# A change to a kernel

A Trainium2 kernel in raw Bass. Each change is traced through the code before it is run; then its result is given, and at the end why.

## The inputs

From the reference program:

~~~python
D_MODEL = 1024
BATCH = 1
SEQ = 512
DEPTH = 1
HEAD_DIM = 64
N_DIFF_HEADS = 4
DIFF_V_DIM = 2 * HEAD_DIM
N_SB_HEADS = 8
DIFF_QK_WIDTH = N_DIFF_HEADS * 2 * HEAD_DIM
DIFF_V_WIDTH = N_DIFF_HEADS * DIFF_V_DIM
SB_WIDTH = N_SB_HEADS * HEAD_DIM
MIX_WIDTH = DIFF_V_WIDTH + SB_WIDTH
QKV_WIDTH = 2 * DIFF_QK_WIDTH + DIFF_V_WIDTH + 3 * SB_WIDTH
QKV_SPLITS = (DIFF_QK_WIDTH, 2 * DIFF_QK_WIDTH, 2 * DIFF_QK_WIDTH + DIFF_V_WIDTH,
              2 * DIFF_QK_WIDTH + DIFF_V_WIDTH + SB_WIDTH,
              2 * DIFF_QK_WIDTH + DIFF_V_WIDTH + 2 * SB_WIDTH)
D_FF = 2816
CONV_WIDTH = 3
N_BUCKETS = 32
MAX_DISTANCE = 128
Q_BLOCK = 128
RMS_EPS = 1e-6
GRID_W = 64
CTX_LEN = 256
N_Q_HEADS = 8
N_KV_HEADS = 2
GROUP = N_Q_HEADS // N_KV_HEADS
WINDOW = 128
BLOCK = 128
ROPE_THETA = 10000.0
N_FOURIER_GROUPS = 4
FOURIER_GROUP_CH = 128
FOURIER_W = N_FOURIER_GROUPS * FOURIER_GROUP_CH
Q_W = N_Q_HEADS * HEAD_DIM
KV_W = N_KV_HEADS * HEAD_DIM
EPS = 1e-6
NEG = -1e30
def setup_inputs(seed=0):
    out = dict(first_inputs(seed))
    for name, value in second_inputs(seed + 1).items():
        if name != "x":
            out[name + "_2"] = value
    return out
def setup_inputs(seed=0):
    import zlib
    import numpy as np
    out = dict(_drawn_inputs(seed))
    spreads = {}
    factors = {'lambda_q1': 3.856,
     'lambda_k1': 2.799,
     'lambda_q2': 23.482,
     'conv_b': 6.78,
     'ctx_2': 3.563,
     'b_mod_2': 6.204,
     'g_pre1_2': 6.377,
     'g_post1_2': 6.934,
     'g_pre2_2': 4.413,
     'g_post2_2': 6.575,
     'sink_2': 8.0,
     'conv_b_2': 42.199}
    for name, (base, spread) in spreads.items():
        noise = np.random.default_rng([zlib.crc32(name.encode()), seed]).standard_normal(out[name].shape)
        drawn = base * np.exp(spread * noise) if base else spread * noise
        out[name] = __import__('jax').numpy.asarray(drawn.astype(out[name].dtype))
    for name, factor in factors.items():
        out[name] = (out[name] * factor).astype(out[name].dtype)
    return out
~~~

## The kernel

This version passes the check below. Parts that the changes do not touch are left out, as marked.

~~~python
import math
import numpy as np
import concourse.bass as bass
from concourse import mybir
T = 512
D = 1024
NF = 22
EPS = 1e-6
LAM_INIT = 0.2
NEG = -1e30
ZCAP = 320.0
SBNEG = -1e5
# ... lines 13 to 24 left out
_CC = [("ident", 128), ("ones", 128), ("tri", 128), ("blk", 128), ("sbmask", 512), ("mlow", 128), ("mhigh", 128),
       ("perm", 128), ("cc", 128), ("sc", 128)]
CCOL = {}
_at = 0
for _n, _w in _CC:
    CCOL[_n] = (_at, _at + _w)
# ... lines 31 to 33 left out
AHEAD = 5
_FIRST = ["sq0", "sk0", "dq0", "dk0", "sv0", "sv1", "sv2", "sv3", "sq1", "sk1", "dv0", "dv1", "dv2", "dv3", "dq1",
          "dk1", "sq2", "sk2", "dq2", "dk2", "sq3", "sk3", "dq3", "dk3"]
_STREAM = [("w_oa", 4), ("w_ob", 4), ("w_up", 44), ("w_down", 22), ("w_k2", 1), ("w_q2", 3), ("w_v2", 1), ("w_q3", 1), ("w_f2", 4), ("w_g2", 16), ("w_dft", 2),
           ("w_p", 8), ("w_out2", 8), ("w_up2", 44), ("w_down2", 22)]
CH = {n: i for i, n in enumerate(_FIRST)}
_at = len(_FIRST)
for _n, _w in _STREAM:
    CH[_n] = _at
    _at += _w
NCHUNK = _at
def build(nc, a, out):
# ... lines 46 to 49 left out
    for name, size in [("H", 32768), ("A", 49152), ("M", 32768), ("X", 16384), ("W", 40960), ("P", 12288),
# ... lines 51 to 54 left out
    def at(name, region, off, shape, dt=f32):
        return nc.alloc_sbuf_tensor_at(name, shape, dt, offset=R[region] + off).ap()
# ... lines 57 to 71 left out
    cchi = at("cchi", "A", 47104, [128, 256], f32r)
    cclo = at("cclo", "A", 48128, [128, 256], f32r)
    identb = at("identb", "K", kk + 4096, [128, 128], bf16)
    mlowb = at("mlowb", "K", kk + 4352, [128, 128], bf16)
    mhighb = at("mhighb", "K", kk + 4608, [128, 128], bf16)
# ... lines 77 to 92 left out
    G_a, G_b, G_c, G_d, G_r, G_s = (at(n, "G", 2048 * i, [128, T])
                                    for i, n in enumerate(("G_a", "G_b", "G_c", "G_d", "G_r", "G_s")))
    G_abcd = (G_a, G_b, G_c, G_d)
    onehot = at("onehot", "M", 0, [33, 640])
    tbl = at("tbl", "M", 2560, [33, 4, 128])
    onehotr = at("onehotr", "E", 0, [33, 640], f32r)
    tblhi = at("tblhi", "E", 2560, [33, 4, 128], f32r)
    tbllo = at("tbllo", "A", 40960, [33, 4, 128], f32r)
    brow = at("brow", "M", 4608, [128, 4, 640])
    VS = at("VS", "A", 0, [128, 4, T])
    VD = at("VD", "A", 8192, [128, 4, T])
    QK = {f"{n}{j}": at(f"{n}_{j}", "A", 16384 + 4096 * i + 2048 * j, [128, T])
          for i, n in enumerate(("sq", "sk", "dq", "dk")) for j in range(2)}
    BW = at("BW", "A", 32768, [128, 4, 512])
    DL = [at(f"DL{i}", "A", 40960 + 4096 * i, [128, 2, 512]) for i in range(2)]
# ... lines 108 to 110 left out
    r1 = at("r1", "E", 6144, [128, T])
    macc4 = at("macc4", "E", 0, [128, 4, 512])
    mix_at = {4: ("M", 0, 2048), 5: ("M", 4096, 6144), 0: ("M", 8192, 10240), 6: ("M", 12288, 14336),
              1: ("M", 16384, 18432), 2: ("M", 20480, 22528), 7: ("A", 16384, 20480), 3: ("A", 24576, 28672)}
    MIX = {k: (at(f"mix{k}hi", r, hi, [128, T], f32r), at(f"mix{k}lo", r, lo, [128, T], f32r))
           for k, (r, hi, lo) in mix_at.items()}
    Z = [at(f"Z{i}", "M", 24576 + 4096 * i, [128, 2, T]) for i in range(2)]
    L0 = at("L0", "X", 0, [128, 2, 512])
    L1 = at("L1", "X", 4096, [128, 2, 384])
    L2 = at("L2", "X", 7168, [128, 2, 256])
    L3 = [at(f"L3{i}", "X", 9216 + 1024 * i, [128, 2, 128]) for i in range(2)]
    lhi = [at("L0hi", "G", 0, [128, 2, 512], f32r), at("L1hi", "G", 4096, [128, 2, 384], f32r),
           at("L2hi", "G", 7168, [128, 2, 256], f32r),
           [at(f"L3{i}hi", "G", 9216 + 1024 * i, [128, 2, 128], f32r) for i in range(2)]]
    llo = [at("L0lo", "X", 0, [128, 2, 512], f32r), at("L1lo", "X", 4096, [128, 2, 384], f32r),
           at("L2lo", "X", 7168, [128, 2, 256], f32r),
           [at(f"L3{i}lo", "X", 9216 + 1024 * i, [128, 2, 128], f32r) for i in range(2)]]
    trir = at("trir", "G", 11264, [128, 128], f32r)
    onesr = at("onesr", "G", 11776, [128, 128], f32r)
    sbr = at("sbr", "X", 11264, [128, T])
    sbt = at("sbt", "X", 13312, [128, T])
    Y_A = at("Y_A", "A", 0, [128, 8, T])
    Y_M = at("Y_M", "M", 0, [128, 8, T])
    PART_O = at("PART_O", "H", 0, [128, 8, T])
    ACTV = at("ACTV", "A", 0, [128, NF, T])
    C = [at(f"C{i}", "M", 2048 * i, [128, T]) for i in range(4)]
    sacc = at("sacc", "M", 6144, [128, T])
    d_at = [("M", 8192), ("M", 12288), ("H", 0), ("H", 4096)]
    Dhi = [at(f"Dhi{i}", *d_at[i], [128, T], f32r) for i in range(4)]
    Dlo = [at(f"Dlo{i}", d_at[i][0], d_at[i][1] + 2048, [128, T], f32r) for i in range(4)]
    Xc = at("Xc", "M", 8192, [128, 8, 256])
    HChi = at("HChi", "M", 16384, [128, 8, 256], f32r)
    HClo = at("HClo", "M", 24576, [128, 8, 256], f32r)
    sq_m = [at(f"sq_m{i}", "M", 2048 * i, [128, T]) for i in range(15)]
    n_v = [[G_a, G_b, sq_m[3]], [G_a, G_b, sq_m[14]]]
    N_PE = 6
    v_pe = [sq_m[8 + c][:, 0:256] for c in range(N_PE)]
    sq_p = [G_s, G_b, G_a, G_c, G_d, sq_m[0], sq_m[1], sq_m[2]]
    sq_s = [at(f"sq_s{i}", "A", 32768 + 2048 * i, [128, T]) for i in range(8)]
# ... lines 150 to 160 stand in the diff
    Ft = at("Ft", "A", 14336, [128, 4, T])
    Fs = at("Fs", "A", 22528, [128, 4, T])
    dftlo = [at(f"dftlo{i}", "P", 4096 * i, [128, 1024], f32r) for i in range(2)]
    AThi = at("AThi", "A", 30720, [128, 4, T], f32r)
# ... lines 165 to 171 stand in the diff
    PB = [[at("PB00", "E", 0, [128, 640]), at("PB01", "E", 2560, [128, 640])],
          [at("PB10", "E", 5120, [128, 640]), at("PB11", "K", kk + 1024, [128, 640])]]
    PT2 = at("PT2", "G", 0, [128, 2, 2, 640])
    ABhi = at("ABhi", "H", 0, [128, 4, 4, 256], f32r)
    ABlo = at("ABlo", "H", 16384, [128, 4, 4, 256], f32r)
    FOhi = at("FOhi", "A", 14336, [128, 4, T], f32r)
    FOlo = at("FOlo", "A", 22528, [128, 4, T], f32r)
    MGhi = at("MGhi", "H", 0, [128, 8, T], f32r)
    MGlo = at("MGlo", "H", 16384, [128, 8, T], f32r)
    mt = [(at("mt0", "G", 3072, [128, T]), at("mt1", "G", 5120, [128, T])),
          (at("mt2", "G", 7168, [128, T]), at("mt3", "G", 9216, [128, T]))]
    PS = nc.alloc_psum_tensor("PS", [128, 8, T], f32).ap()
    class Events(dict):
        def __missing__(self, name):
            self[name] = nc.alloc_semaphore(name)
            return self[name]
    q = Events()
    RS = {n: i + 1 for i, n in enumerate(("x", "p0a", "p0b", "s", "ctx", "p1a", "n0a", "p1b", "n0b", "p2a", "p2b", "n1a", "n1b",
                                          "p3a", "p3b"))}
    STAT = {n: i + 1 for i, n in enumerate(("x", "p0a", "p0b", "s", "p1a", "p1b", "p2a", "p2b", "p3a", "p3b"))}
    HALF = {"a": slice(0, 256), "b": slice(256, 512)}
    FULL = slice(0, T)
    SQ_BANK = {(0, "a"): 6, (0, "b"): 4, (1, "a"): 6, (1, "b"): 6}
    DN_ORDER = (6, 7, 0, 1, 2, 3, 4, 5)
    PY = {0: 0, 1: 10, 2: 25, 3: 35}
    SQ = {0: 0, 1: 10, 2: 26, 3: 36}
    PA = {0: 0, 1: 9, 2: 23, 3: 32}
    XN = {0: 0, 1: 16, 2: 32, 3: 48}
    def nth(h):
        return 8 if h == "b" else 0
    def source(i):
        if i < len(_FIRST):
            return a["w_" + _FIRST[i][:2]][int(_FIRST[i][2])]
        name = [n for n, _ in _STREAM if CH[n] <= i][-1]
        n = i - CH[name]
        if name == "w_p":
            return a["w_pf" if n % 2 else "w_pa"][n // 2]
        if name in ("w_k2", "w_v2"):
            return a["w_kv2"][int(name == "w_v2")]
        if name == "w_q3":
# ... lines 212 to 223 left out
    def load_to(e, state, n):
        while state[0] < min(n, NCHUNK):
            i = state[0]
            if i >= NS:
                e.wait_ge(q["w_done"], i - NS + 1)
            if CH["w_oa"] <= i < CH["w_up"]:
                dst, src = raw[i % NS].rearrange("p (o c) -> p o c", o=2), source_o(i)
                e.dma_start(dst[:, :, 0:384], src[0]).then_inc(q[f"raw_o{i % NS}"], 16)
                e.dma_start(dst[:, :, 384:512], src[1]).then_inc(q[f"raw{i % NS}"], 16)
                state[0] += 1
                continue
            if i < 4:
                e.dma_start(raw[i][:, 512:1024], source(i)[:, 512:1024]).then_inc(q[f"raw{i}"], 16)
                state[0] += 1
                continue
            e.dma_start(raw[i % NS], source(i)).then_inc(q[f"raw{i % NS}"], 16)
            state[0] += 1
# ... lines 241 to 290 left out
    def products(e, o, lhs, rhs, first, last, own=False):
# ... lines 292 to 318 left out
    QK_NTH = {n: i + 1 for i, n in enumerate(["sq0", "sk0", "dq0", "dk0"] + [n for n in UNITS if n[1] != "v"])}
    V_NTH = {n: i + 1 for i, n in enumerate([n for n in UNITS if n[1] == "v"])}
# ... lines 321 to 323 left out
    for t, n in enumerate(HALVES):
        for p, m in enumerate(((n + 1) // 2, n // 2)):
# ... lines 326 to 340 left out
    O_PRIOR = [max([p for p in range(o) if O_BANK[p] == b], default=None) for o, b in enumerate(O_BANK)]
# ... lines 342 to 366 left out
    HN = {h: n for n, h in enumerate(HEADS)}
    def a_geom(p):
        qb, j = p // 4, p % 4
        k0, k1 = max(qb - 1, 0), min(qb + 1, 3)
        return qb, j, k0, k1 - k0 + 1
# ... lines 372 to 378 left out
    def sync_program(e):
        ld = [0]
        def const(name, dst, lo, hi):
            e.dma_start(dst, a["consts"][:, lo:hi]).then_inc(q["l_ones" if name == "ones" else "l_masks"], 16)
# ... lines 383 to 385 left out
            e.dma_start(raw[i][:, 0:512], source(i)[:, 0:512]).then_inc(q[f"raw_o{i}"], 16)
        for i in range(1, 4):
            e.dma_start(X[:, 2 * i:2 * i + 2, :], a["x"][:, 2 * i:2 * i + 2, :]).then_inc(q[f"l_x{i}"], 16)
            load_to(e, ld, i)
        load_to(e, ld, 4)
        e.dma_start(vec[:, ng:NV], a["vec"][:, ng:NV]).then_inc(q["l_vec"], 16)
        const("ones", ones, *CCOL["ones"])
        e.dma_start(onehot, a["onehot"]).then_inc(q["l_onehot"], 16)
        load_to(e, ld, 5)
        const("ident", ident, *CCOL["ident"])
        const("tri", tri, *CCOL["tri"])
        const("blk", blk, *CCOL["blk"])
        const("sbmask", sbmask, *CCOL["sbmask"])
        mod_load(e, 0)
        mod_load(e, 1)
        load_to(e, ld, 4 + NS)
        e.wait_ge(q["brow"], 5)
        e.dma_start(a["scratch"], brow).then_inc(q["l_brow"], 16)
        mod_load(e, 2)
        mod_load(e, 3)
        e.wait_ge(q["l_brow"], 16)
        win = bass.AP(tensor=a["scratch"].tensor, offset=127, ap=[[4 * 640 - 1, 128], [640, 4], [1, 512]])
        e.dma_start(BW, win).then_inc(q["l_brow"], 16)
        for t in range(len(HALVES)):
            load_to(e, ld, LEFT[t] + NS)
            for n in range(4, 16):
                if T_MOD_AT[n - 2] == t:
                    mod_load(e, n)
        load_to(e, ld, CH["w_oa"] + 1 + NS)
        e.wait_ge(q["sb_tri"], 16)
        e.wait_ge(q["mix"], HN["sb", 3] + 1)
        e.dma_start(X, a["x"]).then_inc(q["l_xback"], 16)
        load_to(e, ld, CH["w_up"] + NS)
        e.wait_ge(q["w_done"], CH["w_up"])
        e.dma_start(Xc, a["ctx"]).then_inc(q["l_xback"], 16)
        mod_load(e, 16)
        mod_load(e, 17)
        load_to(e, ld, CH["w_down"] + NS)
# ... lines 424 to 432 stand in the diff
        e.wait_ge(q["n_lo"], 16)
        e.dma_start(ropeC, a["rope"][:, 0, :]).then_inc(q["l_rope"], 16)
        e.dma_start(ropeS, a["rope"][:, 1, :]).then_inc(q["l_rope"], 16)
        load_to(e, ld, CH["w_p"] + NS)
        e.wait_ge(q["w_done"], CH["w_p"])
        mod_load(e, 40)
        mod_load(e, 41)
        for o, ns in enumerate(((42, 43), (44,), (45, 46), (47,))):
            load_to(e, ld, CH["w_out2"] + o + NS)
            for n in ns:
                mod_load(e, n)
        load_to(e, ld, NCHUNK)
        for c in range(0, 8, 2):
            e.wait_ge(q["x_new"], XN[3] + c + 2)
            e.dma_start(out[:, c:c + 2, HALF["a"]], X[:, c:c + 2, HALF["a"]]).then_inc(q["l_out"], 16)
        for c in (0, 2, 6, 4):
            if c < N_PE:
                e.wait_ge(q["x_out"], c + 2)
            else:
                e.wait_ge(q["x_new"], XN[3] + 8 + c - N_PE + 2)
            e.dma_start(out[:, c:c + 2, HALF["b"]], X[:, c:c + 2, HALF["b"]]).then_inc(q["l_out"], 16)
        e.wait_ge(q["l_out"], 128)
        e.nop().then_inc(q["end"], 1)
    def tensor_program(e):
        def acc_columns(g, bank, at):
            e.wait_ge(q["mod_acc"], MOD_OPS[4 * g + 4])
            for n in range(4):
                for v in range(mod_vectors(g)):
                    last = e.matmul(PS[:, bank, at + 2 * n + v:at + 2 * n + v + 128], mod_sum(g, v)[:, 128 * n:128 * n + 128],
                                    ones, start=True, stop=True)
            last.then_inc(q["mcol"], 1)
        e.wait_ge(q["warm"], 1)
        for _ in range(5):
            e.matmul(PS[:, 7, 0:384], G_r[:, 0:128], G_r[:, 0:384], start=True, stop=True)
        for k in range(0, 4, 2):
            for j in range(4):
                if k == 0:
                    e.wait_ge(q["w_lo_first"], j + 1)
# ... lines 471 to 568 left out
        def d_scores(s):
            h, qb = d_geom(s)
            n = 128 * (qb + 1)
# ... lines 572 to 574 left out
            for m in range(2):
                p = slice(64 * m, 64 * m + 64)
                last = e.matmul(PS[:, b + m, 0:n], QK[f"dq{h % 2}"][p, 128 * qb:128 * qb + 128],
# ... lines 578 to 587 left out
        def d_values(s):
            h, qb = d_geom(s)
# ... lines 590 to 593 left out
            elif qb == 3:
                e.wait_ge(q["head_v"], HN["d", h - 1] + 1)
            for i in range(qb + 1):
                last = e.matmul(PS[:, 5, 128 * qb:128 * qb + 128], VD[:, i, 128 * h:128 * h + 128],
                                DT[:, 128 * i:128 * i + 128], start=i == 0, stop=i == qb)
# ... lines 599 to 741 left out
        def down(layer, i0, bank_free):
# ... lines 743 to 751 left out
            for h in "ab":
                for i, o in enumerate(DN_ORDER):
# ... lines 754 to 776 left out
        def group_half_a(layer, cs, sq):
            for k in range(8):
                e.wait_ge(q["n_lo"], 16 * layer + k + 1)
                for j, c in enumerate(cs):
# ... lines 781 to 783 left out
                             k == 7)
                if k == 5:
                    e.wait_ge(q["r_ln"], RS[f"p{layer + 1}b"])
                if layer == 0 and k in (5, 6):
                    squares_sum(layer, "b", 2 * k - 10, sq)
                    squares_sum(layer, "b", 2 * k - 9, sq)
                if layer == 1 and k == 5:
                    for c in range(8):
                        squares_sum(layer, "b", c, sq)
            if layer == 0:
                for c in range(4, 8):
                    squares_sum(layer, "b", c, sq)
        def group_half_b(layer, cs):
            for k in range(5):
                e.wait_ge(q["n_lo"], 16 * layer + 8 + k + 1)
                for j, c in enumerate(cs):
                    products(e, PS[:, j, HALF["b"]], wtile(c, k), (Hhi[:, k, HALF["b"]], Hlo[:, k, HALF["b"]]), k == 0,
                             False)
            for j, c in enumerate(cs):
                for k in range(5, 8):
                    if j == 0:
                        e.wait_ge(q["n_lo"], 16 * layer + 8 + k + 1)
                    last = products(e, PS[:, j, HALF["b"]], wtile(c, k), (Hhi[:, k, HALF["b"]], Hlo[:, k, HALF["b"]]),
                                    False, k == 7)
                last.then_inc(q["w_done"], 1)
        cK, cV = CH["w_k2"], CH["w_v2"]
        e.wait_ge(q["p_y"], PY[1] + 9)
        acc_columns(4, 7, 0)
        acc_columns(5, 7, 8)
        e.wait_ge(q["r_ln"], RS["p1a"])
        for c in range(8):
            squares_sum(0, "a", c, sq_a)
        for g in range(6, 10):
            acc_columns(g, 7, 8 * (g - 4))
        cs = [cK, CH["w_q2"], CH["w_q2"] + 1, CH["w_q2"] + 2]
        e.wait_ge(q["r_ln"], RS["n0a"])
        e.wait_ge(q["p_y"], PY[1] + 15)
        post_stat(PA[1] + 14, 4, HALF["b"])
# ... lines 822 to 835 stand in the diff
                last = e.transpose(PS[:, 4, 128 * i:128 * i + 128], VT[:, 128 * i:128 * i + 128], ident)
            last.then_inc(q["v2_mm"], 1)
# ... lines 838 to 849 stand in the diff
            if i == 0:
                if n == 0:
                    e.wait_ge(q["mod"], 5)
                elif n <= 4:
                    e.wait_ge(q["f_fold"], 2 * n)
                else:
                    e.wait_ge(q["g_ev"], n - 4)
            chunk_product(e, CH["w_f2"] + n, hx, 7, range(4 * i, 4 * i + 4))
            half[0] += 1
# ... lines 859 to 865 stand in the diff
                e.wait_ge(q["v2_ev"], 3)
            else:
                e.wait_ge(q["a_e"], 3 * (p - 1) + 2)
# ... lines 869 to 886 stand in the diff
            e.wait_ge(q["a_n"], 2 * p + 2)
# ... lines 888 to 894 stand in the diff
                for i in range(n):
                    o = 640 * h + 128 * i
                    last = e.transpose(tp[:, o:o + 128], PB[p % 2][h][:, 128 * i:128 * i + 128], ident)
            last.then_inc(q["a_tr"], 1)
        def a_values(v):
            qb, j, k0, nl = a_geom(2 * v)
# ... lines 901 to 915 stand in the diff
            if t % 2 and t >= 3:
# ... lines 917 to 924 stand in the diff
                fill()
        e.wait_ge(q["bm_cc"], 4)
        for n in range(16):
            g, st = n // 4, n % 4
            if n < 4:
                e.wait_ge(q["a_e"], 47)
            else:
                e.wait_ge(q["ab_lo"], n - 3)
            e.wait_ge(q["f_lo"], g + 1)
            products(e, PS[:, n % 4, 0:256], (Fhi[:, g, 128 * st:128 * st + 128], Flo[:, g, 128 * st:128 * st + 128]),
                     (cchi, cclo), True, True).then_inc(q["ab_mm"], 1)
        for c in range(2):
            e.wait_ge(q["w_lo"], CH["w_dft"] + c + 1)
        for g in range(4):
            if g < 2:
                e.wait_ge(q["a_pt"], 16)
            else:
                e.wait_ge(q["fo_lo"], g - 1)
            for r in range(2):
                for i in range(4):
                    trig, s = i // 2, i % 2
                    st = 2 * r + s
                    e.wait_ge(q["ab_lo"], 4 * g + st + 1)
                    x = (ABhi[:, g, st, 128 * trig:128 * trig + 128], ABlo[:, g, st, 128 * trig:128 * trig + 128])
                    w = (parity_first(whi[(CH["w_dft"] + trig) % NS])[:, s, r, :], parity_first(dftlo[trig])[:, s, r, :])
                    last = products(e, PS[:, 4 + g % 2, 256 * r:256 * r + 256], x, w, i == 0, i == 3)
                    if g == 3 and r and s:
                        last.then_inc(q["w_done"], 1)
            if g < 3:
                last.then_inc(q["fo_mm"], 1)
        for o in range(8):
            b, h = 2 * (o % 3), o % 2
            ca, cf = CH["w_p"] + o // 2 * 2, CH["w_p"] + o // 2 * 2 + 1
            if o < 3:
                e.wait_ge(*[(q["ab_lo"], 14), (q["ab_lo"], 16), (q["fo_lo"], 4)][o])
            else:
                e.wait_ge(q["mg_ab"], 2 * (o - 2))
            e.wait_ge(q["a_olo"], 8)
# ... lines 963 to 1032 left out
    def scalar_program(e):
        hs = [0]
        def split_to(n):
            hi_to(e, hs, n)
# ... lines 1037 to 1200 left out
        for n, (o, h) in enumerate(O_LAST):
            cols = HALF[h] if h else FULL
            if h != "b":
                split_to(CH["w_ob"] + min(o // 2, 2) + AHEAD)
# ... lines 1205 to 1259 left out
        for n in range(2 * NF):
            if n in (0, 1):
                split_to(CH["w_up"] + n + 7)
            elif n >= 4:
                split_to(CH["w_up"] + n + AHEAD)
# ... lines 1265 to 1274 left out
        def down(layer, i0):
            ln_exp(e)
            prep_hi(layer, i0, 2)
            for f in range(NF - 2):
                if f + 3 < NF:
                    prep_hi(layer, i0, f + 3)
                split_to(i0 + f + AHEAD)
            split_to(i0 + NF - 2 + AHEAD)
            post = 2 * layer + 1
            for h in "ab":
                for i, o in enumerate(DN_ORDER):
# ... lines 1286 to 1319 left out
        split_to(CH["w_q3"])
# ... lines 1321 to 1326 left out
        act(KC, PS[:, 6, 256:512], ACT.Copy, "kvc_ev")
        e.wait_ge(q["kvc_mm"], 2)
        act(VCt, PS[:, 5, 0:256], ACT.Copy, "kvc_ev")
        e.wait_ge(q["w_done"], CH["w_k2"] + 1)
        act(K2, PS[:, 0, :], ACT.Copy, "qk2_ev")
        for j in range(3):
            e.wait_ge(q["w_done"], CH["w_q2"] + j + 1)
            act(Q2[:, j, :], PS[:, 1 + j, :], ACT.Copy, "qk2_ev")
        split_to(CH["w_f2"])
        e.wait_ge(q["w_done"], CH["w_q3"])
        act(VT, PS[:, 4, :], ACT.Copy, "v2_ev")
        split_to(CH["w_q3"] + AHEAD)
        e.wait_ge(q["w_done"], CH["w_f2"])
        act(Q2[:, 3, :], PS[:, 6, :], ACT.Copy, "qk2_ev")
        e.wait_ge(q["v2_mm"], 1)
        act(V2, PS[:, 4, :].rearrange("p (a b) -> p a b", a=4), ACT.Copy, "v2_ev")
        e.wait_ge(q["v2_mm"], 2)
        act(VC, PS[:, 0, 0:256].rearrange("p (a b) -> p a b", a=2), ACT.Copy, "v2_ev")
        half = [0]
        def fill():
# ... lines 1347 to 1349 left out
                return
            split_to(CH["w_f2"] + n + AHEAD)
            e.wait_ge(q["w_done"], CH["w_f2"] + n + 1)
            if n < 4:
                act(Ft[:, n, 256:512], PS[:, 7, 256:512], ACT.Copy, "f_t")
            if 1 <= n <= 4:
                e.wait_ge(q["f_fold"], 2 * n)
                act(Fhi[:, n - 1, :], Fs[:, n - 1, :], ACT.Copy, "f_hi")
            if n >= 4:
                if n == 4:
                    e.wait_ge(q["bm_cc"], 3)
                    e.wait_ge(q["rp"], 15)
                if n == 18:
                    e.wait_ge(q["bm_cc"], 4)
                act(GT[:, n - 4, :], PS[:, 7, :], ACT.Copy, "g_ev")
        def a_exps(p):
            n = 128 * (a_geom(p)[3] + 2)
            flat = [PS[:, 2 * h:2 * h + 2, :].rearrange("p a b -> p (a b)") for h in range(2)]
            e.wait_ge(q["a_st"], 5 * p + 3)
            if p >= 2:
                e.wait_ge(q["a_tr"], p - 1)
            for h in range(2):
                act(PB[p % 2][h][:, 0:n], flat[h][:, 0:n], ACT.Exp, "a_e", bias=anm[:, p % 2, h:h + 1],
                    scale=0.125, accum_out=asum[:, p % 2, h:h + 1])
            act(ask[:, p % 2, :], ask[:, p % 2, :], ACT.Exp, "a_e")
        def a_turned(p):
            n = 128 * (a_geom(p)[3] + 2)
            tp = PS[:, 4:7, :].rearrange("p a b -> p (a b)")[:, 0:1280].rearrange("p (a b) -> p a b", a=2)
            e.wait_ge(q["a_tr"], p + 1)
            if p >= 2:
                e.wait_ge(q["a_pv"], p // 2)
            act(PT2[:, :, p % 2, 0:n], tp[:, :, 0:n], ACT.Copy, "a_pt")
        def a_out(v):
            qb, j, k0, nl = a_geom(2 * v)
            e.wait_ge(q["a_pv"], v + 1)
            act(AThi[:, j:j + 2, 128 * qb:128 * qb + 128], PS[:, 6, 256:512].rearrange("p (a b) -> p a b", a=2), ACT.Copy,
                "a_ohi")
        fill()
# ... lines 1388 to 1394 stand in the diff
            if t < 16:
                a_exps(t)
            for _ in range(A_FILL[t][0] if t < 18 else 0):
                fill()
            if 0 <= t - 1 < 16:
                a_turned(t - 1)
            for _ in range(A_FILL[t][1] if t < 18 else 0):
                fill()
        for n in range(16):
            e.wait_ge(q["ab_mm"], n + 1)
            if n == 0:
                e.wait_ge(q["w_done"], CH["w_dft"])
            act(ABhi[:, n // 4, n % 4, :], PS[:, n % 4, 0:256], ACT.Copy, "ab_hi")
        split_to(CH["w_dft"] + AHEAD)
        for g in range(4):
            e.wait_ge(q["fo_mm"], g + 1) if g < 3 else e.wait_ge(q["w_done"], CH["w_p"])
            act(by_parity(FOhi[:, g, :]), PS[:, 4 + g % 2, :].rearrange("p (r m) -> p r m", r=2), ACT.Copy, "fo_hi")
        split_to(CH["w_p"] + AHEAD - 1)
        for o in range(8):
            if o % 2 == 0:
                split_to(CH["w_p"] + o + AHEAD)
            for i in (o, 8 + o):
                e.wait_ge(q["g_ev"], i + 1)
                act(GT[:, i, :], GT[:, i, :], ACT.Sigmoid, "sig")
            if o % 2 and o < 7:
                split_to(CH["w_p"] + o + 1 + AHEAD)
            e.wait_ge(q["mg_v"], o + 1)
            if o == 0:
                e.wait_ge(q["w_done"], CH["w_p"])
            act(MGhi[:, o, :], mt[o % 2][0], ACT.Copy, "mg_hi")
        split_to(CH["w_out2"] + AHEAD)
        for o in range(6):
            if o == 0:
                e.wait_ge(q["mg_lo"], 8)
            split_to(CH["w_out2"] + o + AHEAD)
            e.wait_ge(q["w_done"], CH["w_out2"] + o + 1)
            post_chunk(2, o, o, OUT_BANK[o], FULL, o - 2 if o >= 3 else 0)
        ln_exp(e)
# ... lines 1433 to 1461 left out
        split_to(CH["w_up2"] + 4 + AHEAD - 1)
        for n in range(2 * NF):
            f = n // 2
            if n >= 4:
                split_to(CH["w_up2"] + n + AHEAD)
# ... lines 1467 to 1481 left out
    def vector_program(e):
        ls = [0]
        def split_to(n):
            lo_to(e, ls, n)
        def tt(o, x, y, op, sem):
            return e.tensor_tensor(o, x, y, op).then_inc(q[sem], 1)
# ... lines 1488 to 1493 left out
        def first_lo(i):
            e.wait_ge(q["w_hi_first"], i + 1)
            tt(wlo[i][:, 0:512], raw[i][:, 0:512], whi[i][:, 0:512].bitcast(f32), ALU.subtract, "w_lo_first")
# ... lines 1497 to 1510 left out
        tt(lprod, vc("lam", n=2), vc("lam", 2, n=2), ALU.mult, "setup")
# ... lines 1512 to 1518 left out
        tt(tbllo, tbl, tblhi.bitcast(f32), ALU.subtract, "tbl_lo")
        e.wait_ge(q["setup_act"], 2)
        tt(lamc, lexp[:, 0:1], lexp[:, 1:2], ALU.subtract, "setup")
# ... lines 1522 to 1524 left out
        def qk_out(u):
# ... lines 1526 to 1533 left out
            tt(QK[f"{n[:2]}{j % 2}"], PS[:, bank, :], r1, ALU.mult, "qk_ev")
# ... lines 1535 to 1550 left out
        def sb_log_lo(s):
# ... lines 1552 to 1554 left out
            tt(lo, lbuf(j, kb), hi.bitcast(f32), ALU.subtract, "sb_lo")
# ... lines 1556 to 1560 left out
        def d_logits(s):
            h, qb = d_geom(s)
            n, b, l = 128 * (qb + 1), PAIR["d", s][0], DL[s % 2]
# ... lines 1564 to 1572 left out
        def d_weights(s):
# ... lines 1574 to 1578 left out
            tt(drl[:, g, 0:1], drs[:, g, 1:2], lamc, ALU.mult, "d_ch")
# ... lines 1580 to 1586 left out
        def head_lo(head, v):
            hi, lo = MIX[4 + head[1] if head[0] == "sb" else head[1]]
            e.wait_ge(q["mix_hi"], HN[head] + 1)
            tt(lo, v, hi.bitcast(f32), ALU.subtract, "mix")
# ... lines 1591 to 1610 left out
        def mod_add(g, bank, at):
            v = mod_vectors(g)
            e.wait_ge(q["mcol"], g + 1)
            tt(MOD[:, 4 * g:4 * g + 4, 0:v], PS[:, bank, at:at + 8].rearrange("p (j e) -> p j e", e=2)[:, :, 0:v],
               vc("bmod", 4 * g, n=4).unsqueeze(2).to_broadcast([128, 4, v]), ALU.add, "mod")
        def mod_adds(g, h, bank):
            e.wait_ge(q["mcol"], h)
            tt(MOD[:, 4 * g:4 * h, 0], PS[:, bank, 0:8 * (h - g)].rearrange("p (j e) -> p j e", e=2)[:, :, 0],
# ... lines 1619 to 1666 left out
        def post_sum(layer, n, m, i, cols, sq=None):
# ... lines 1668 to 1670 left out
            tt(G_s[:, cols], G_s[:, cols], (sq or G_abcd[i % 2])[:, cols], ALU.add, "p_acc")
        def residual(layer, h, c, gains, at=None):
# ... lines 1673 to 1678 left out
            tt(v, (Y_M if layer == 2 else Y_A)[:, c, cols], G_r[:, cols], ALU.mult, "p_v")
            e.wait_ge(q["p_v"], n + 1)
            stt(X[:, c, cols], v, gains[:, c:c + 1], X[:, c, cols], ALU.mult, ALU.add, "x_new")
        for n, (o, h) in enumerate(O_LAST):
            cols = HALF[h] if h else FULL
            if h != "b":
                split_to(CH["w_ob"] + min(o // 2, 2) + AHEAD)
# ... lines 1686 to 1689 left out
            tt(Y_A[:, o, cols], PS[:, o % 5, cols], PART_O[:, o, cols], ALU.add, "p_y")
# ... lines 1691 to 1712 left out
        for c in range(1, 8):
# ... lines 1714 to 1717 left out
            tt(sq_s[0], sq_s[0], sq_s[c], ALU.add, "s_acc")
# ... lines 1719 to 1722 left out
        def prep_lo(layer, f):
            e.wait_ge(q["dd_hi"], NF * layer + f + 1)
            tt(Dlo[f % 4], ACTV[:, f, :], Dhi[f % 4].bitcast(f32), ALU.subtract, "dd_lo")
        def up1_second(n):
# ... lines 1727 to 1733 left out
            if is_val:
                e.wait_ge(q["up_g"], f + 1)
                e.wait_ge(q["up_c"], 2 * n + 2)
                tt(ACTV[:, f, :], C[(n - 1) % 4], C[n % 4], ALU.mult, "up_act")
        e.wait_ge(q["r"], RS["s"])
        for n in range(2 * NF):
            if n in (1, 2):
                split_to(CH["w_up"] + n + 6)
            elif n >= 4:
                split_to(CH["w_up"] + n + AHEAD)
# ... lines 1744 to 1748 left out
            tt(G_abcd[n % 2], PS[:, n % 6, :], G_s, ALU.mult, "up_u")
# ... lines 1750 to 1752 left out
        def down(layer, i0):
            prep_lo(layer, 2)
            for f in range(NF - 2):
# ... lines 1756 to 1759 left out
                split_to(i0 + f + AHEAD)
            split_to(i0 + NF - 2 + AHEAD)
            def first_b():
                o = DN_ORDER[0]
                e.wait_ge(q["dn_o"], 15 * layer + 9)
                ts(Y_A[:, o, HALF["b"]], PS[:, o, HALF["b"]], 1.0, 1.0, ALU.mult, ALU.mult, "p_yb")
            for i in range(1, 8):
                post_sum(2 * layer + 1, i, i, i, HALF["a"])
                if layer == 0 and i == 1:
                    first_b()
            if layer:
                first_b()
        def down_sums_b(layer, i0, i1):
            for i in range(i0, i1):
                post_sum(2 * layer + 1, 8 + i, 7 + i, i, HALF["b"], sq_p[i])
        down(0, CH["w_down"])
        def normed(layer, h, gains, shift):
            cols, n = HALF[h], 16 * layer + nth(h)
            e.wait_ge(q["r"], RS[f"n{layer}{h}"])
            for c in range(10):
                if c < 8:
                    if c >= 3:
                        e.wait_ge(q["n_lo"], n + c - 2)
                    elif c == 0:
                        e.wait_ge(q["x_new"], XN[layer + 1] + nth(h) + 8)
                        e.wait_ge(q["gains"], 2 if layer == 0 else 4)
                    stt(n_v[layer][c % 3][:, cols], X[:, c, cols], gains[:, c:c + 1], G_r[:, cols], ALU.mult, ALU.mult, "n_v")
                if c > 1:
                    e.wait_ge(q["n_hi"], n + c - 1)
                    stt(Hlo[:, c - 2, cols], n_v[layer][(c - 2) % 3][:, cols], shift(c - 2), Hhi[:, c - 2, cols].bitcast(f32),
                        ALU.add, ALU.subtract, "n_lo")
        down_sums_b(0, 1, 3)
        for c in range(8):
            residual(1, "a", c, vc("g_post2", n=8))
        down_sums_b(0, 3, 8)
        split_to(CH["w_v2"])
        normed(0, "a", G1, lambda c: MOD[:, c, 0:1])
        for c in range(8):
# ... lines 1798 to 1826 stand in the diff
            tt(Fs[:, n, 0:256], PS[:, 7, 0:256], Ft[:, n, 256:512], ALU.add, "f_fold")
            tt(Fs[:, n, 256:512], PS[:, 7, 0:256], Ft[:, n, 256:512], ALU.subtract, "f_fold")
        def fill():
            n, i = half[0] // 2, half[0] % 2
            half[0] += 1
            if i == 0:
                return
            if 0 < n < 4:
                fold(n)
            split_to(CH["w_f2"] + n + AHEAD)
            if 2 <= n <= 5:
                e.wait_ge(q["f_hi"], n - 1)
                tt(Flo[:, n - 2, :], Fs[:, n - 2, :], Fhi[:, n - 2, :].bitcast(f32), ALU.subtract, "f_lo")
        def a_stats(p):
            qb, j, k0, nl = a_geom(p)
            n, i = 128 * (nl + 2), p % 2
            flat = PS[:, 0:4, :].rearrange("p (a b) c -> p a (b c)", a=2)
            sink = vc("sink", n=8).rearrange("p (e j) -> p j e", e=2)[:, j, :]
            nsk = nsink.rearrange("p (e j) -> p j e", e=2)[:, j, :]
            e.wait_ge(q["a_qk"], 2 * p + 2)
            e.tensor_reduce(amx[:, i, :], flat[:, :, 0:n], AX.X, ALU.max, negate=True).then_inc(q["a_st"], 1)
            e.wait_ge(q["a_st"], 5 * p + 1)
            if p >= 2:
                e.wait_ge(q["a_e"], 3 * (p - 2) + 3)
            stt(anm[:, i, :], amx[:, i, :], 0.125, nsk, ALU.mult, ALU.min, "a_st")
            e.wait_ge(q["a_st"], 5 * p + 2)
            tt(ask[:, i, :], anm[:, i, :], sink, ALU.add, "a_st")
        def a_scaled(p):
            n, i = 128 * (a_geom(p)[3] + 2), p % 2
            e.wait_ge(q["a_e"], 3 * p + 3)
            tt(atot[:, i, :], asum[:, i, :], ask[:, i, :], ALU.add, "a_st")
            e.wait_ge(q["a_st"], 5 * p + 4)
            e.reciprocal(arc[:, i, :], atot[:, i, :]).then_inc(q["a_st"], 1)
            e.wait_ge(q["a_st"], 5 * p + 5)
            for h in range(2):
                x = PB[i][h][:, 0:n]
                ts(x, x, arc[:, i, h:h + 1], 1.0, ALU.mult, ALU.mult, "a_n")
        def a_out_lo(v):
            qb, j, k0, nl = a_geom(2 * v)
            cols = slice(128 * qb, 128 * qb + 128)
            e.wait_ge(q["a_ohi"], v + 1)
# ... lines 1868 to 1874 stand in the diff
            if t == 3:
                e.wait_ge(q["const_hi"], 3)
# ... lines 1877 to 1884 stand in the diff
                fill()
            if t < 16:
                a_scaled(t)
            for _ in range(A_FILL[t][1] if t < 18 else 0):
                fill()
        for n in range(16):
            e.wait_ge(q["ab_hi"], n + 1)
            if n == 0:
                e.wait_ge(q["w_done"], CH["w_dft"])
            tt(ABlo[:, n // 4, n % 4, :], PS[:, n % 4, 0:256], ABhi[:, n // 4, n % 4, :].bitcast(f32), ALU.subtract,
               "ab_lo")
        split_to(CH["w_dft"] + AHEAD)
        for g in range(4):
            e.wait_ge(q["fo_hi"], g + 1)
            tt(by_parity(FOlo[:, g, :]), PS[:, 4 + g % 2, :].rearrange("p (r m) -> p r m", r=2),
               by_parity(FOhi[:, g, :]).bitcast(f32), ALU.subtract, "fo_lo")
        split_to(CH["w_p"] + AHEAD - 1)
        for o in range(8):
            b, h = 2 * (o % 3), o % 2
            u, v = mt[o % 2]
            if o < 7:
                split_to(CH["w_p"] + (o + AHEAD if o % 2 == 0 else o + 1 + AHEAD))
            e.wait_ge(q["sig"], 2 * o + 2)
            if h == 0:
                e.wait_ge(q["p_mm"], o + 1)
            else:
                e.wait_ge(q["w_done"], CH["w_p"] + o)
            if o >= 2:
                e.wait_ge(q["mg_lo"], o - 1)
            tt(u, PS[:, b, :], GT[:, o, :], ALU.mult, "mg_ab")
            if h == 0:
                e.wait_ge(q["p_mm"], o + 2)
            else:
                e.wait_ge(q["w_done"], CH["w_p"] + o + 1)
            tt(v, PS[:, b + 1, :], GT[:, 8 + o, :], ALU.mult, "mg_ab")
            e.wait_ge(q["mg_ab"], 2 * o + 2)
            tt(u, u, v, ALU.add, "mg_v")
            e.wait_ge(q["mg_hi"], o + 1)
            tt(MGlo[:, o, :], u, MGhi[:, o, :].bitcast(f32), ALU.subtract, "mg_lo")
        for o in range(6):
            mod_part((4, 3, 3, 2, 2, 2)[o])
            split_to(CH["w_out2"] + o + AHEAD)
# ... lines 1927 to 1944 left out
        tt(P2, MOD[:, 40:48, 0], vc("h_post2", n=8), ALU.mult, "gains")
        def up2_second(n):
# ... lines 1947 to 1953 left out
            else:
                e.wait_ge(q["up2_s"], f + 1)
                e.wait_ge(q["w_done"], CH["w_up2"] + n + 1)
                tt(ACTV[:, f, :], src, dst, ALU.mult, "up2_act")
        split_to(CH["w_up2"] + 4 + AHEAD - 1)
        for n in range(2 * NF):
            if n >= 4:
                split_to(CH["w_up2"] + n + AHEAD)
# ... lines 1962 to 2013 left out
def _shapes_only():
# ... lines 2015 to 2017 left out
    def put(name, v):
        c[:, CCOL[name][0]:CCOL[name][1]] = v
# ... lines 2020 to 2030 left out
    put("perm", (i[:, None] == src[None, :]))
# ... lines 2032 to 2047 left out
    rope = np.zeros((128, 2, 512), np.float32)
    for p in range(128):
        pos = row if p % 64 < 32 else col
        ang = (pos * inv[p % 16]).astype(np.float32)
        rope[p, 0] = np.cos(ang)
        rope[p, 1] = np.sin(ang) * (-1.0 if p % 32 < 16 else 1.0)
# ... lines 2054 to 2056 left out
    return c, onehot, rope, np.ascontiguousarray(dft)
def kernel(**inputs):
# ... lines 2059 to 2096 left out
    consts, onehot, rope, dft = _shapes_only()
# ... lines 2098 to 2103 left out
    arrays = {
        "vec": vec, "consts": consts, "onehot": onehot, "rope": rope,
# ... lines 2106 to 2112 left out
        "w_f2": by_out(win[:, 768:1280]), "w_g2": by_out(win[:, 1280:3328]), "w_dft": dft,
# ... lines 2114 to 2128 left out
~~~

## The check

Each version is built for the chip and then run in the instruction-level simulator with its race detector on. The run must end, and the outputs must be finite and agree with the reference within bounds. A version can fail by a data race, a semaphore race, a deadlock, NaN or inf, wrong values, a read of memory that it has not written, or a refusal by the build. The simulator fills memory that was never written with NaN and refuses most reads of bytes that still belong to an earlier tile.

## Change 1, to the kernel above

~~~diff
--- before.py
+++ after.py
@@ -150,11 +150,12 @@
     sq_a = [G_c, G_d, sq_m[0], sq_m[1], sq_m[4], sq_m[5], sq_m[6], sq_m[7]]
     sq_b = [G_c, G_d, *sq_m[8:14]]
     Q2 = at("Q2", "A", 0, [128, 4, T])
-    K2 = at("K2", "A", 8192, [128, T])
+    KK = at("KK", "A", 8192, [128, 2048])
+    K2 = KK[:, 0:T]
     V2 = at("V2", "A", 10240, [128, 4, 128])
     VT = at("VT", "M", 0, [128, T])
     VCt = at("VCt", "M", 2048, [128, 256])
-    KC = at("KC", "A", 12288, [128, 256])
+    KC = KK[:, 1024:1280]
     VC = at("VC", "A", 13312, [128, 2, 128])
     Fhi = at("Fhi", "A", 14336, [128, 4, T], f32r)
     Flo = at("Flo", "A", 22528, [128, 4, T], f32r)
@@ -165,7 +166,6 @@
     ATlo = at("ATlo", "A", 38912, [128, 4, T], f32r)
     ropeC = at("ropeC", "G", 8192, [128, T])
     ropeS = at("ropeS", "G", 10240, [128, T])
-    permc = at("permc", "M", 28672, [128, 128])
     bmf = at("bmf", "M", 29184, [128, 2, 128])
     ccs = at("ccs", "M", 31744, [128, 256])
     GT = at("GT", "M", 0, [128, 16, T])
@@ -424,9 +424,8 @@
         for n in range(18, 40):
             load_to(e, ld, CH["w_down"] + D_MOD_AT[n - 2] + NS)
             mod_load(e, n)
-        load_to(e, ld, CH["w_f2"])
+        load_to(e, ld, CH["w_q3"])
         e.wait_ge(q["kvc_mm"], 2)
-        e.dma_start(permc, a["consts"][:, CCOL["perm"][0]:CCOL["perm"][1]]).then_inc(q["l_c2"], 16)
         e.dma_start(bmf, a["consts"][:, CCOL["mlow"][0]:CCOL["mhigh"][1]].rearrange("p (a b) -> p a b", a=2)
                     ).then_inc(q["l_c2"], 16)
         e.dma_start(ccs, a["consts"][:, CCOL["cc"][0]:CCOL["sc"][1]]).then_inc(q["l_c2"], 16)
@@ -822,14 +821,6 @@
         group_half_a(0, cs, sq_a)
         context_product(cV, 5, HALF["a"])
         group_half_b(0, cs)
-        def rope(i, x):
-            e.wait_ge(q["qk2_ev"], i + 1)
-            if i:
-                e.wait_ge(q["rp"], 3 * (i - 1) + 1)
-            else:
-                e.wait_ge(q["l_c2"], 48)
-                e.wait_ge(q["kvc_ev"], 2)
-            e.matmul(PS[:, 5, :], permc, x, start=True, stop=True).then_inc(q["rp_mm"], 1)
         def v_turn():
             e.wait_ge(q["v2_ev"], 1)
             for i in range(4):
@@ -838,12 +829,10 @@
             for i in range(2):
                 last = e.transpose(PS[:, 0, 128 * i:128 * i + 128], VCt[:, 128 * i:128 * i + 128], ident)
             last.then_inc(q["v2_mm"], 1)
-        e.wait_ge(q["kvc_ev"], 1)
+        e.wait_ge(q["kvc_ev"], 2)
         chunk_product(e, cV, hx, 4)
-        rope(0, K2)
         e.wait_ge(q["r_ln"], RS["n0b"])
         chunk_product(e, CH["w_q3"], hx, 6)
-        rope(1, Q2[:, 0, :])
         half = [0]
         def fill():
             n, i = half[0] // 2, half[0] % 2
@@ -859,7 +848,9 @@
         def a_scores(p):
             qb, j, k0, nl = a_geom(p)
             flat = [PS[:, 2 * h:2 * h + 2, :].rearrange("p a b -> p (a b)") for h in range(2)]
-            masks = [(0, mlowb)] * (qb > 0) + [(128 * (nl - 1), mhighb)] * (qb < 3)
+            masks = [(0, mlowb)] * (qb > 0) + [(128 if nl == 2 else 512, mhighb)] * (qb < 3)
+            seg = 1024 - 128 * k0
+            own_and_context = KK[:, 128 * k0:128 * k0 + 2 * seg].rearrange("p (a b) -> p a b", a=2)[:, :, 0:256]
             if p == 0:
                 e.wait_ge(q["bm_cc"], 3)
                 e.wait_ge(q["qk2_ev"], 4)
@@ -869,18 +860,16 @@
             e.wait_ge(q["rp"], 3 * j + 6)
             qq = [Q2[64 * h:64 * h + 64, j, 128 * qb:128 * qb + 128] for h in range(2)]
             for h in range(2):
-                e.matmul(flat[h][:, 0:128 * nl], qq[h], K2[64 * h:64 * h + 64, 128 * k0:128 * (k0 + nl)],
+                e.matmul(flat[h][:, 0:512].rearrange("p (a b) -> p a b", a=2), qq[h], own_and_context[64 * h:64 * h + 64],
                          start=True, stop=False)
+            if nl == 3:
+                for h in range(2):
+                    e.matmul(flat[h][:, 512:640], qq[h], K2[64 * h:64 * h + 64, 128 * (k0 + 2):128 * (k0 + 3)],
+                             start=True, stop=False)
             for h in range(2):
-                for i, (o, m) in enumerate(masks):
-                    e.matmul(flat[h][:, o:o + 128], identb, m, start=False,
-                             stop=i == len(masks) - 1)
-            for c0, c1 in [(0, 256)] if nl == 2 else [(0, 128), (128, 256)]:
-                for h in range(2):
-                    last = e.matmul(flat[h][:, 128 * nl + c0:128 * nl + c1], qq[h], KC[64 * h:64 * h + 64, c0:c1],
-                                    start=True, stop=True)
-                    if c1 == 256:
-                        last.then_inc(q["a_qk"], 1)
+                for o, m in masks:
+                    last = e.matmul(flat[h][:, o:o + 128], identb, m, start=False, stop=True)
+                last.then_inc(q["a_qk"], 1)
         def a_turn(p):
             n = a_geom(p)[3] + 2
             tp = PS[:, 4:7, :].rearrange("p a b -> p (a b)")
@@ -888,7 +877,8 @@
             if p:
                 e.wait_ge(q["a_pt"], p)
             else:
-                e.wait_ge(q["rp"], 13)
+                e.wait_ge(q["kvc_ev"], 2)
+                e.wait_ge(q["qk2_ev"], 5)
             if p >= 2 and p % 2 == 0:
                 e.wait_ge(q["a_olo"], p // 2)
             for h in range(2):
@@ -901,15 +891,13 @@
             e.wait_ge(q["a_pt"], 2 * v + 2)
             for i in range(nl + 2):
                 for h in range(2):
-                    w = V2[:, k0 + i, 64 * h:64 * h + 64] if i < nl else VC[:, i - nl, 64 * h:64 * h + 64]
+                    w = VC[:, i - 2, 64 * h:64 * h + 64] if i in (2, 3) else V2[:, k0 + min(i, 2), 64 * h:64 * h + 64]
                     last = e.matmul(PS[64 * h:64 * h + 64, 6, 256:512], w, PT2[:, h, :, 128 * i:128 * i + 128],
                                     start=i == 0, stop=i == nl + 1, skip_group_check=True)
             last.then_inc(q["a_pv"], 1)
         fill()
         v_turn()
-        rope(2, Q2[:, 1, :])
         fill()
-        rope(3, Q2[:, 2, :])
         for t in range(18):
             if t < 16:
                 a_scores(t)
@@ -917,8 +905,6 @@
                 a_values((t - 3) // 2)
             for _ in range(A_FILL[t][0]):
                 fill()
-            if t == 0:
-                rope(4, Q2[:, 3, :])
             if 0 <= t - 1 < 16:
                 a_turn(t - 1)
             for _ in range(A_FILL[t][1]):
@@ -1388,7 +1374,7 @@
         fill()
         for t in range(19):
             if t == 3:
-                e.wait_ge(q["l_c2"], 48)
+                e.wait_ge(q["l_c2"], 32)
                 act(cchi, ccs, ACT.Copy, "const_hi")
             if t % 2 and 3 <= t < 18:
                 a_out((t - 3) // 2)
@@ -1798,29 +1784,33 @@
             residual(1, "b", c, vc("g_post2", n=8))
         split_to(CH["w_q3"])
         normed(0, "b", G1, lambda c: MOD[:, c, 0:1])
-        e.wait_ge(q["l_c2"], 48)
+        e.wait_ge(q["l_c2"], 32)
         ts(mlowb, bmf[:, 0, :], 1.0, 1.0, ALU.mult, ALU.mult, "bm_cc")
         ts(mhighb, bmf[:, 1, :], 1.0, 1.0, ALU.mult, ALU.mult, "bm_cc")
         ts(identb, ident, 1.0, 1.0, ALU.mult, ALU.mult, "bm_cc")
         def rope(i, x):
-            e.wait_ge(q["rp_mm"], i + 1)
+            e.wait_ge(q["qk2_ev"], i + 1)
             if i == 0:
                 e.wait_ge(q["l_rope"], 32)
             else:
                 e.wait_ge(q["rp"], 3 * i)
-            tt(G_b, PS[:, 5, :], ropeS, ALU.mult, "rp")
+            e.stream_shuffle(G_b, x, [p ^ 16 for p in range(32)]).then_inc(q["rp_turn"], 1)
+            e.wait_ge(q["rp_turn"], i + 1)
             tt(x, x, ropeC, ALU.mult, "rp")
+            tt(G_b, G_b, ropeS, ALU.mult, "rp")
             e.wait_ge(q["rp"], 3 * i + 2)
             tt(x, x, G_b, ALU.add, "rp")
+        rope(0, K2)
+        rope(1, Q2[:, 0, :])
         split_to(CH["w_f2"])
-        rope(0, K2)
         mod_adds(4, 10, 7)
         e.wait_ge(q["mod"], 5)
         tt(P1, MOD[:, 16:24, 0], vc("h_post1", n=8), ALU.mult, "gains")
         stt(G2, MOD[:, 32:40, 0], 1.0, vc("h_pre2", n=8), ALU.add, ALU.mult, "gains")
-        split_to(CH["w_q3"] + AHEAD)
-        rope(1, Q2[:, 0, :])
-        rope(2, Q2[:, 1, :])
+        for i in range(2, 5):
+            rope(i, Q2[:, i - 1, :])
+            if i < 4:
+                split_to(CH["w_f2"] + i - 1)
         half = [0]
         def fold(n):
             e.wait_ge(q["f_t"], n + 1)
@@ -1868,7 +1858,6 @@
             tt(ATlo[:, j:j + 2, cols], PS[:, 6, 256:512].rearrange("p (a b) -> p a b", a=2),
                AThi[:, j:j + 2, cols].bitcast(f32), ALU.subtract, "a_olo")
         fold(0)
-        rope(3, Q2[:, 2, :])
         fill()
         fill()
         for t in range(19):
@@ -1877,8 +1866,6 @@
                 tt(cclo, ccs, cchi.bitcast(f32), ALU.subtract, "bm_cc")
             if t < 16:
                 a_stats(t)
-            if t == 0:
-                rope(4, Q2[:, 3, :])
             if t % 2 and 3 <= t < 18:
                 a_out_lo((t - 3) // 2)
             for _ in range(A_FILL[t][0] if t < 18 else 0):
~~~

### Trace

1. Hunks in order.
- `KK` [128,2048] fp32 at A+8192; `K2` and `KC` become slices of it.
- `permc` and its DMA go; `l_c2` now ends at 32; sync `load_to` stops at `w_q3`.
- Tensor: `rope` matmuls (bank 5, `rp_mm`) removed; `kvc_ev` wait raised to 2.
- `a_scores`: new operand `own_and_context`, new column layout, banks 0 to 3.
- `a_turn(0)`: waits `kvc_ev` 2 and `qk2_ev` 5 instead of `rp` 13.
- `a_values`: new block order.
- Scalar and vector: `l_c2` waits 32.
- Vector `rope`: `stream_shuffle` into `G_b`, new `rp_turn`; all five ropes moved ahead of `fold(0)`, with `split_to` calls rearranged.

2. Layout of `KK`. It spans A bytes 8192 to 16384. `K2` is 8192 to 10240 and `KC`, columns 1024 to 1280, is 12288 to 13312; both match the old offsets. `KK` overlaps `V2`, `VC` and the first 2048 bytes of `Ft`. `own_and_context` starts at column 128·k0 with step `seg`. k0=0: seg 1024, columns 0:256 and 1024:1280, slice end 2048. k0=1: seg 896, columns 128:384 and 1024:1280, end 1920. k0=2: seg 768, columns 256:512 and 1024:1280. Only `K2` and `KC` bytes are addressed, both written under `KK` by the scalar `act` copies and by rope. The steps are below one row of 2048 elements.

3. Scores. qb=0: nl=2, mask `mhighb` at 128. qb=1: k0=0, blocks 0,1 at 0:256, context at 256:512, block 2 at 512:640; `mlowb` at 0, `mhighb` at 512. qb=2: k0=1, blocks 1,2 then block 3 at 512. qb=3: k0=2, nl=2, `mlowb` at 0 on block 2. `a_values` picks V2 blocks k0, k0+1 for i=0,1, `VC` for i=2,3 and V2 k0+2 for i=4, which agrees. Each bank receives one `start=True` matmul and then masks with `start=False` onto written columns, so they accumulate. For qb=1 and qb=2 each bank's group is closed by its one mask with `stop=True`. `a_qk` still rises by 2 per p; the Trainium skill, "TensorE: Matmul & The Clock Gate", states matmuls complete in program order, so the last mask of h=1 covers all writes.

4. Semaphore counts. `l_c2`: two DMAs, 32, both waits changed. `rp`: three per rope, 15 in total; `rp` ≥ 3j+6 in `a_scores` still means rope j+1 done. Inside rope(i): shuffle, wait `rp_turn` i+1, then `x` overwritten and `G_b` scaled, wait 3i+2, add. The next shuffle waits `rp` 3i before rewriting `G_b`. `p ^ 16` matches the sign pattern `p % 32 < 16` of `rope[p, 1]`; the `src` of the old `perm` is left out. Both SBUF inputs start at partition 0.

5. Is the new vector order free of cycles? Vector now runs rope(0) and rope(1) before `split_to(CH["w_f2"])`. Their waits are `qk2_ev` 1 and 2 and `l_rope` 32. Chunk numbers: `w_q3` = `w_v2`+1, `w_f2` = `w_q3`+1. Scalar issues `K2` and `Q2[:,0..2]` copies after `w_done` from `group_half_b`, before its own `split_to(CH["w_f2"])`, so `qk2_ev` 1 to 4 do not need the low part of `w_q3`.

6. Sync side. `l_rope` is issued after `load_to(e, ld, CH["w_q3"])`, `kvc_mm` 2, `n_lo` 16. `load_to(n)` loads chunks below n, so chunk `w_q3` now comes in `load_to(CH["w_p"] + NS)`, after the rope DMAs. Those DMAs need `n_lo` 16 from `normed(0,"b")`, which precedes the ropes on vector. Scalar `split_to(CH["w_q3"])` and vector `split_to(CH["w_q3"])` are taken by name to cover chunks below `w_q3`, already loaded; `hi_to` and `lo_to` are left out. `load_to(CH["w_f2"])` loads chunk `w_q3` once `w_done` ≥ `w_q3`−NS+1; with `AHEAD` 5, moving it later removes a block from sync and adds none.

7. rope(4) needs `qk2_ev` 5. Scalar order: `split_to(w_f2)`, wait `w_done` `w_q3`, `VT` copy, `split_to(CH["w_q3"] + AHEAD)` (high parts up to `w_f2`+3), wait `w_done` `w_f2`, copy `Q2[:,3]`. Vector by then has split up to `w_f2`+2 exclusive (i=2: `w_f2`+1, i=3: `w_f2`+2). Tensor needs the low part of `w_q3` only, supplied by `split_to(w_f2)` after rope(1). Does scalar's high split of `w_f2`+3 wait on vector? Region W is 40960 bytes and P 12288; NS and `hi_to` are left out. Chunk `w_f2`+3 with NS ≥ 5 needs `w_done` ≥ `w_f2`−1, given by the `cV` product, whose low part was split before `normed(0,"b")`. No printed line makes a cycle. Its load comes from sync after the rope DMAs.

8. Low parts later. Old code split to `w_q3`+5 = `w_f2`+4; new stops at `w_f2`+2. Tensor's two early fills use chunk `w_f2`+0. Vector runs `fold(0)`, then `fill` twice: n=0, i=1 gives `split_to(w_f2+5)`. `fold(0)` waits `f_t` 1, from scalar after `w_done` `w_f2`+1, needing chunk `w_f2`, `mod` 5 and `v_turn`. The catch-up happens before `a_stats(0)`, so chunk `w_f2`+2 is never awaited behind a blocked vector.

9. Waits removed with the tensor `rope`. They were `qk2_ev` i+1, `rp`, `l_c2`, `kvc_ev` 2. Bank 4 write by `cV`: now waits `kvc_ev` 2. Bank 6 write by `w_q3`: `KC` copy read bank 6, covered by `kvc_ev` 2. Does `v_turn` write bank 0 while scalar still reads it into `K2`? It waits `v2_ev` 1, incremented by the `VT` copy, which is queued after the `K2` copy on the scalar engine. Formerly `rope(0)` had waited `qk2_ev` 1 directly. The Trainium skill, "PSUM — Partial Sum Buffer", states the scalar queue is strict FIFO; it is a read by an earlier activation against a write released by a later one's completion. `VCt`, read by `v_turn`, is covered by `kvc_ev` 2. `a_scores(0)` waits `qk2_ev` 4, `v2_ev` 3 and `rp` 6. `a_turn(0)` writes banks 4 to 6: bank 4 covered by `v2_ev` 3, bank 5 by `kvc_ev` 2, bank 6 by `qk2_ev` 5.

10. What else did `rp` 13 guard? `a_turned` writes `PT2`, G bytes 0 to 10240, over `G_b` (2048 to 4096) and `ropeC` (8192 to 10240). Its wait is `a_tr` 1, after `a_n` 2 from `a_scaled(0)`, which itself waits `a_e` 3 from `a_exps(0)`, behind that one's wait for `a_st` 3 from `a_stats(0)`; `a_stats(0)` and `a_scaled(0)` follow rope(4) on vector. `a_scaled` is several semaphore waits behind the final add, and `rp` waits inside rope(4) cover the two products. The final add reading `G_b` is ordered by vector program order before the instruction that raises `a_n`.

11. First write of `G_b` by the shuffle. Earlier users are `n_v[0][1]`, read by scalar (`n_hi`) and by vector (`n_lo`). rope(0) waits `l_rope` 32, issued after `n_lo` 16, and each `n_lo` waited its `n_hi`. `bmf` and `ccs` over `HClo` keep the `kvc_mm` 2 wait.

12. Weighing. No certain fault was found. Possible ones, in order met: a build objection to the full-128-partition `stream_shuffle` or the two-segment fp32 moving operand, on which the Trainium skill does not say more than that later dims step along the partition; a race report at step 9 or 10. The riskiest new access is the `own_and_context` read, closed by `e.wait_ge(q["kvc_ev"], 2)` and `e.wait_ge(q["rp"], 3 * j + 6)`. The version is expected to pass.

Verdict before the run: it passes the check (chance of passing: 70 in 100).

### Result

The version passed the check. It also gave the right result on a Trainium2 chip.

## Why change 1 passed

A near version read memory that it had not written, or went out of bounds:

~~~text
RuntimeError: Attempt to read data for sbuf tensor KK_198 (id: 155) accessed memory that's potentially conflicting with
  - K2_193 (line 56, 
~~~

From that version to this one:

~~~diff
--- before.py
+++ after.py
@@ -151,10 +151,10 @@
     sq_b = [G_c, G_d, *sq_m[8:14]]
     Q2 = at("Q2", "A", 0, [128, 4, T])
-    K2 = at("K2", "A", 8192, [128, T])
+    KK = at("KK", "A", 8192, [128, 2048])
+    K2 = KK[:, 0:T]
     V2 = at("V2", "A", 10240, [128, 4, 128])
     VT = at("VT", "M", 0, [128, T])
     VCt = at("VCt", "M", 2048, [128, 256])
-    KC = at("KC", "A", 12288, [128, 256])
-    KK = at("KK", "A", 8192, [128, 2048])
+    KC = KK[:, 1024:1280]
     VC = at("VC", "A", 13312, [128, 2, 128])
     Fhi = at("Fhi", "A", 14336, [128, 4, T], f32r)
~~~

The most fragile new access is the moving operand `own_and_context` in `a_scores`. It reads two key blocks and the context keys in one pattern through the tensor `KK`. The rule comes from the check's statement and the message: the simulator refuses most reads of bytes that still belong to another tile.

The lines that keep it right are `K2 = KK[:, 0:T]` and `KC = KK[:, 1024:1280]`. With them, `act(K2, PS[:, 0, :], ...)`, `act(KC, PS[:, 6, 256:512], ...)` and rope's `tt(x, x, G_b, ALU.add, "rp")` all write under `KK`. For k0 = 0, 1, 2 the read covers columns 0:256, 128:384 or 256:512, plus 1024:1280. That is only `K2` and `KC` bytes, so the overlap with `V2`, `VC` and `Ft` is never addressed.

The near version kept `K2` and `KC` as separate tensors at 8192 and 12288 and laid `KK` over them. The bytes were last written under `K2`, so the read through `KK_198` was refused as conflicting with `K2_193`. The reading instruction is likely the first matmul of `a_scores(0)`; the message does not name it. The addresses and waits are the same in both versions, so on the chip the near version would likely read the same data (not run).

The trace in hindsight. The forecast was right. Step 2 decided it: the addressed bytes are "both written under `KK`".

Step 12 holds for the order of the accesses but is incomplete where it says the read is "closed by `e.wait_ge(q["kvc_ev"], 2)`" and `rp`. The near version has those same waits and failed; the slice definitions of `K2` and `KC` also had to hold.

Steps 4, 6 and 7 rested on left-out lines: the `src` of `perm`, `hi_to`, `lo_to` and `NS`.

The result settles the build doubts on `stream_shuffle` and the two-segment operand, the race doubts of steps 9 and 10 for the detector, and the `p ^ 16` guess, since values were right on the chip.

To carry over. When a new tensor is laid over existing buffers so that one access pattern can read them together, check that the writers write through that tensor, with the old names made slices of it. Also check that the pattern addresses only those bytes.
